# A change to a kernel

A Trainium2 kernel in Tile for eight cores. Each change is traced through the code before it is run; then its result is given, and at the end why.

## The inputs

From the reference program:

~~~python
D_MODEL = 1024
BATCH = 1
SEQ = 2048
DEPTH = 1
N_MIXERS = 2
MEM_LEN = 256
GDN_HEADS = 8
GDN_HEAD_DIM = D_MODEL // GDN_HEADS
GDN_WIDTH = GDN_HEADS * GDN_HEAD_DIM
CONV_WIDTH = 4
CHUNK = 64
DIFF_HEADS = 8
DIFF_HEAD_DIM = D_MODEL // (2 * DIFF_HEADS)
DIFF_WIDTH = 2 * DIFF_HEADS * DIFF_HEAD_DIM
Q_BLOCK = 128
MEM_HEADS = 4
MEM_HEAD_DIM = 128
MEM_WIDTH = MEM_HEADS * MEM_HEAD_DIM
D_FF = 4 * D_MODEL
ALPHA = (2.0 * DEPTH) ** 0.25
BETA_INIT = (8.0 * DEPTH) ** -0.25
LN_EPS = 1e-5
RMS_EPS = 1e-6
GDN_IN = 4 * GDN_WIDTH + 2 * GDN_HEADS + MEM_WIDTH
DIFF_IN = 3 * DIFF_WIDTH + MEM_WIDTH
GDN_CAT = GDN_WIDTH + MEM_WIDTH
DIFF_CAT = DIFF_WIDTH + MEM_WIDTH
kernel_name = 'hybrid_gdn_diffattn_memxattn_deepnorm'
_drawn_inputs = setup_float32
def setup_float32(seed: int = 0) -> dict:
    key = jax.random.key(0)
    ks = iter(jax.random.split(key, 40))
    nrm = lambda shape, s: jax.random.normal(next(ks), shape, jnp.float32) * s
    gain = lambda n: 1.0 + nrm((n,), 0.02)
    bias = lambda n: nrm((n,), 0.02)
    d = D_MODEL
    inp = {}
    inp['x'] = nrm((BATCH, SEQ, d), 1.0)
    inp['mem'] = nrm((BATCH, MEM_LEN, d), 1.0)
    inp['mem_ln_g'] = gain(d)
    inp['mem_ln_b'] = bias(d)
    inp['w_mem_kv'] = nrm((d, 2 * MEM_WIDTH), d ** -0.5)
    inp['l0_w_in'] = nrm((d, GDN_IN), d ** -0.5)
    inp['l0_conv_w'] = nrm((CONV_WIDTH, 3 * GDN_WIDTH), CONV_WIDTH ** -0.5)
    inp['l0_a_log'] = jnp.log(jax.random.uniform(next(ks), (GDN_HEADS,), jnp.float32, 1.0, 16.0))
    dt = jnp.exp(jax.random.uniform(next(ks), (GDN_HEADS,), jnp.float32, math.log(1e-3), math.log(1e-1)))
    inp['l0_dt_bias'] = dt + jnp.log(-jnp.expm1(-dt))
    inp['l0_gate_norm_w'] = gain(GDN_HEAD_DIM)
    inp['l0_w_out'] = nrm((GDN_CAT, d), GDN_CAT ** -0.5 * BETA_INIT)
    inp['l0_ln1_g'] = gain(d)
    inp['l0_ln1_b'] = bias(d)
    inp['l0_w_ff1'] = nrm((d, D_FF), d ** -0.5)
    inp['l0_w_ff2'] = nrm((D_FF, d), D_FF ** -0.5 * BETA_INIT)
    inp['l0_ln2_g'] = gain(d)
    inp['l0_ln2_b'] = bias(d)
    inp['l1_w_in'] = nrm((d, DIFF_IN), d ** -0.5)
    inp['l1_lambda_q1'] = nrm((DIFF_HEAD_DIM,), 0.1)
    inp['l1_lambda_k1'] = nrm((DIFF_HEAD_DIM,), 0.1)
    inp['l1_lambda_q2'] = nrm((DIFF_HEAD_DIM,), 0.1)
    inp['l1_lambda_k2'] = nrm((DIFF_HEAD_DIM,), 0.1)
    inp['l1_subln_w'] = gain(2 * DIFF_HEAD_DIM)
    inp['l1_w_out'] = nrm((DIFF_CAT, d), DIFF_CAT ** -0.5 * BETA_INIT)
    inp['l1_ln1_g'] = gain(d)
    inp['l1_ln1_b'] = bias(d)
    inp['l1_w_ff1'] = nrm((d, D_FF), d ** -0.5)
    inp['l1_w_ff2'] = nrm((D_FF, d), D_FF ** -0.5 * BETA_INIT)
    inp['l1_ln2_g'] = gain(d)
    inp['l1_ln2_b'] = bias(d)
    return inp
def setup_float32(seed=0):
    import zlib
    import numpy as np
    out = dict(_drawn_inputs(seed))
    spreads = {}
    factors = {'mem_ln_g': 8.0,
     'mem_ln_b': 29.39,
     'l0_gate_norm_w': 26.736,
     'l0_ln1_g': 2.709,
     'l0_ln1_b': 2.8,
     'l0_ln2_g': 8.084,
     'l0_ln2_b': 8.148}
    for name, (base, spread) in spreads.items():
        noise = np.random.default_rng([zlib.crc32(name.encode()), seed]).standard_normal(out[name].shape)
        drawn = base * np.exp(spread * noise) if base else spread * noise
        out[name] = __import__('jax').numpy.asarray(drawn.astype(out[name].dtype))
    for name, factor in factors.items():
        out[name] = (out[name] * factor).astype(out[name].dtype)
    return out
def setup_inputs():
    return {k: jnp.asarray(v).astype(jnp.bfloat16) for k, v in setup_float32(0).items()}
~~~

## The kernel

This version passes the check below.

~~~python
import numpy as np
import concourse.bass as bass
import concourse.tile as tile
from concourse import mybir
from concourse.replica_groups import get_cc_xor_peer_info
from concourse.kernels.custom_comms.mesh import (
    tile_mesh_allgather_device,
    tile_mesh_alltoall_device,
)
F32 = mybir.dt.float32
BF = mybir.dt.bfloat16
ALU = mybir.AluOpType
ACTF = mybir.ActivationFunctionType
AX = mybir.AxisListType
ALPHA = 2.0 ** 0.25
GROUPS = [list(range(8))]
def input_shard_spec():
    return {}
def _consts():
    p = np.arange(128)
    c64 = np.arange(64)
    loc = p % 64
    blk = p // 64
    c = {}
    c["ident"] = np.eye(128)
    c["gt"] = ((p[:, None] > p[None, :]) & (blk[:, None] == blk[None, :])) * 1.0
    c["le"] = ((p[:, None] <= p[None, :]) & (blk[:, None] == blk[None, :])) * 1.0
    c["blk0"] = np.repeat((blk == 0)[:, None], 128, 1) * 1.0
    c["blk1"] = np.repeat((blk == 1)[:, None], 128, 1) * 1.0
    c["le64"] = (loc[:, None] <= c64[None, :]) * 1.0
    c["lt64n"] = (loc[:, None] < c64[None, :]) * -1.0
    c["eye64"] = (loc[:, None] == c64[None, :]) * 1.0
    for s in (1, 2, 4, 8, 16, 32):
        same = (loc[:, None] // (2 * s)) == (c64[None, :] // (2 * s))
        m = same & ((loc[:, None] % (2 * s)) < s) & ((c64[None, :] % (2 * s)) >= s)
        c["lev%d" % s] = m * 1.0
    return c
MASK_CONSTS = ["gt", "le", "blk0", "blk1"]
BF_CONSTS = ["le64", "lt64n", "ident", "eye64", "lev1", "lev2", "lev4", "lev8", "lev16", "lev32"]
def kernel(tc, ins, outs):
    nc = tc.nc
    V, S, P, T, SP = nc.vector, nc.scalar, nc.gpsimd, nc.tensor, nc.sync
    x = ins["x"][0]
    out = outs[0][0]
    w_in = ins["l0_w_in"].rearrange("(k p) n -> p k n", p=128)
    pid = SP.partition_id()
    from contextlib import ExitStack
    with ExitStack() as es:
        cp = es.enter_context(tc.tile_pool(name="cp", bufs=1))
        sp = es.enter_context(tc.tile_pool(name="sp", bufs=1))
        mp = es.enter_context(tc.tile_pool(name="mp", bufs=1))
        pp = es.enter_context(tc.tile_pool(name="pp", bufs=1, space=bass.MemoryType.PSUM))
        KB = 1024
        def mt_(off, shape, dt, name):
            return mp.tile(shape, dt, offset=int(off * KB), name=name)
        slots = {}
        def region(base, items):
            o = base
            for nm, kb, n in items:
                slots[nm] = [o, kb, n, 0]
                o += kb * n
            return o
        def rot(nm, shape, dt):
            s = slots[nm]
            off = s[0] + s[1] * (s[3] % s[2])
            s[3] += 1
            return mt_(off, shape, dt, nm)
        region(56, [("r0", 4, 1), ("hT", 8, 1), ("x10", 2, 1), ("x1T0", 2, 1), ("yo0", 1, 2)])
        slots["pr"] = [56, 1, 4, 0]
        region(56, [("mem", 4, 1), ("mlT", 4, 1), ("mkv", 4, 1), ("mv", 2, 1), ("mq", 2, 1), ("mine", 0.5, 1)])
        assert region(74, [("xt", 2, 4), ("xT", 8, 2), ("xoT", 2, 2), ("mg", 2, 1), ("mb", 2, 1)]) <= 106
        assert region(106, [("e", 2, 2), ("t1", 1, 2), ("acc", 2, 1), ("wA", 8, 1), ("wmq", 8, 1), ("wkv", 2, 1), ("pre", 1.03125, 6)]) <= 138.25
        GB = 138.25
        gend = region(GB, [
            ("kT", 1, 2), ("qT", 1, 1), ("vT", 1, 1),
            ("gle", 1, 1), ("D", 0.5, 1), ("DnS", 0.5, 2), ("DI", 0.5, 2), ("egr", 1, 2),
            ("kd", 1, 1), ("nkg", 1, 1), ("qd", 1, 1),
            ("nL", 0.5, 1), ("AT", 0.5, 1), ("Cs", 0.5, 6), ("TT", 0.5, 2), ("TM", 0.5, 2), ("Y", 0.5, 2),
            ("zg", 1, 4), ("sqq", 1, 2), ("t2", 1, 3),
            ("kdB", 2, 2), ("AB", 1, 2), ("MT", 2, 2), ("QT", 1, 2), ("vt", 1, 2),
        ])
        region(GB + 32, [("r1", 4, 1), ("x11", 2, 1), ("x1T1", 2, 1), ("yo1", 1, 2)])
        for h in range(2):
            slots["rel%d" % h] = [slots["yo%d" % h][0], 1, 2, 0]
        def psum(tag, bufs, cols=512, dt=F32):
            return pp.tile([128, cols], dt, tag=tag, bufs=bufs, name="ps_" + tag)
        mm_state = {"next": 0, "fix": None}
        def mmps(cols=512, dt=F32):
            b = mm_state["fix"]
            if b is None:
                b = mm_state["next"]
                mm_state["next"] = 1 - b
            return psum("mm%d" % b, 1, cols, dt)
        def on_bank(b, f, *a):
            mm_state["fix"] = b
            f(*a)
            mm_state["fix"] = None
        def fps(cols=512, dt=F32):
            return psum("f", 2, cols, dt)
        def lps(cols=512, dt=F32):
            return psum("l", 2, cols, dt)
        SB = psum("S", 1)
        def tiny(nm, q, n):
            return (psum("o", 1, n) if nm == "p4o" else fps(n))[:]
        cn = _consts()
        import ml_dtypes
        arr = np.concatenate([cn[k] for k in MASK_CONSTS], 1).astype(ml_dtypes.bfloat16)
        tmask = nc.inline_tensor(np.ascontiguousarray(arr), name="cmask")
        cmask = cp.tile([128, arr.shape[1]], BF, name="cmask")
        arrb = np.concatenate([cn[k] for k in BF_CONSTS], 1).astype(ml_dtypes.bfloat16)
        tb = nc.inline_tensor(np.ascontiguousarray(arrb), name="cbf")
        cbf = cp.tile([128, arrb.shape[1]], BF, name="cbf")
        C = {}
        o = 0
        for k in MASK_CONSTS:
            C[k] = cmask[:, o : o + cn[k].shape[1]]
            o += cn[k].shape[1]
        o = 0
        for k in BF_CONSTS:
            C[k] = cbf[:, o : o + cn[k].shape[1]]
            o += cn[k].shape[1]
        SP.dma_start(out=cbf[:], in_=tb[:, :])
        ident = C["ident"]
        xts = {}
        def load_x(q):
            for t in range(4):
                xx = rot("xt", [128, 1024], BF)
                i = q * 4 + t
                (SP if q or t % 2 == 0 else S).dma_start(out=xx[:], in_=x[i * 128 : (i + 1) * 128, :])
                xts[i] = xx
        load_x(0)
        wA = rot("wA", [128, 8, 512], BF)
        def load_wA(j):
            SP.dma_start(out=wA[:, :, j * 128 : (j + 1) * 128], in_=w_in[:, :, bass.ds(pid * 128 + j * 1024, 128)])
        gw = cp.tile([128, 1], BF, name="gw")
        S.dma_start(out=gw[:], in_=ins["l0_gate_norm_w"].rearrange("(p o) -> p o", o=1))
        load_wA(1)
        cw = cp.tile([128, 3, 4], BF, name="cw")
        for j in range(3):
            SP.dma_start(
                out=cw[:, j, :],
                in_=ins["l0_conv_w"][:, bass.ds(pid * 128 + j * 1024, 128)].rearrange("t c -> c t"),
            )
        wab = cp.tile([128, 8, 2], BF, name="wab")
        for j in range(2):
            SP.dma_start(out=wab[:, :, j : j + 1], in_=w_in[:, :, bass.ds(pid + 4096 + 8 * j, 1)])
        sc2 = cp.tile([128, 2], BF, name="sc2")
        SP.dma_start(out=sc2[:, 0:1], in_=ins["l0_a_log"][bass.ds(pid, 1)].partition_broadcast(128))
        SP.dma_start(out=sc2[:, 1:2], in_=ins["l0_dt_bias"][bass.ds(pid, 1)].partition_broadcast(128))
        SP.dma_start(out=cmask[:], in_=tmask[:, :])
        load_wA(0)
        load_wA(2)
        load_wA(3)
        S.preload_act_table_set("exp_and_others")
        ones_b = cp.tile([128, 128], BF, name="ones_b")
        V.memset(ones_b[:], 1.0)
        warm = psum("o", 1, 128)
        for _ in range(24):
            T.matmul(warm[:], lhsT=ones_b[:], rhs=ones_b[:], start=True, stop=True)
        hp = cp.tile([128, 4], F32, name="hp")
        V.memset(hp[:], 0.5)
        hm = cp.tile([128, 4], F32, name="hm")
        V.memset(hm[:], -0.5)
        def after(inst, earlier):
            tc.add_manual_dep(
                inst.ins,
                earlier.ins.name,
                mybir.DependencyInfo(mybir.DependencyClass.NoSync, mybir.DependencyReason.DATA),
                reason="order",
            )
        cwf = cp.tile([128, 12], F32, name="cwf")
        dg = cp.tile([128, 8, 128], BF, name="dg")
        nea = cp.tile([128, 1], F32, name="nea")
        dtb = cp.tile([128, 1], F32, name="dtb")
        hgw = cp.tile([128, 1], F32, name="hgw")
        def setup(prev):
            first = V.tensor_copy(cwf[:], cw[:].rearrange("p a b -> p (a b)"))
            after(first, prev)
            for j in (4, 5, 6, 7, 0, 1, 2, 3):
                (V if j // 4 == 1 else P).tensor_scalar(dg[:, j, :], ident, cwf[:, j : j + 1], None, ALU.mult)
            S.activation(nea[:], sc2[:, 0:1], ACTF.Exp)
            V.tensor_scalar(nea[:], nea[:], -1.0, None, ALU.mult)
            V.tensor_copy(dtb[:], sc2[:, 1:2])
            after(V.tensor_scalar(hgw[:], gw[:], 0.5, None, ALU.mult), prev)
        eye4 = C["eye64"].unsqueeze(1).broadcast_to([128, 4, 64])
        kdBs = [rot("kdB", [128, 4, 2, 128], BF) for _ in range(2)]
        ABs = [rot("AB", [128, 4, 2, 64], BF) for _ in range(2)]
        for i in range(2):
            P.memset(kdBs[i][:], 0.0)
            P.memset(ABs[i][:], 0.0)
        def fl(t):
            return t[:].rearrange("p a b -> p (a b)")
        def silu2(dst, ps):
            e = rot("e", [128, 512], F32)
            S.activation(e[:], ps[:], ACTF.Tanh, scale=0.5)
            V.scalar_tensor_tensor(dst, e[:], 1.0, ps[:], ALU.add, ALU.mult)
        pre = {}
        zgs = {}
        zparts = {}
        z_fill = {}
        abs_ = {}
        xg = {}
        def gather_x():
            own = own_xT(1)
            every = mt_(24, [128, 8, 1024], BF, "xg")
            tile_mesh_allgather_device(tc, every[:], own[:].rearrange("p k c -> p (k c)"), "R p f -> S p R f", replica_groups=GROUPS)
            xg["v"] = every[:].rearrange("p r (k c) -> p r k c", k=8)
        def own_xT(h):
            ps = mmps(1024, BF)
            pv = ps[:].rearrange("p (k c) -> p k c", k=8)
            for k in range(8):
                T.transpose(pv[:, k, :], M["xo"][h][:, k * 128 : (k + 1) * 128], ident)
            M["xoT", h] = rot("xoT", [128, 8, 128], BF)
            S.copy(M["xoT", h][:], pv)
            return M["xoT", h]
        def front(q):
            if q < 2:
                xT = rot("xT", [128, 8, 512], BF)
                def cols_of(k):
                    return xT[:, k, :]
                def tok_of(t, k):
                    return xT[:, k, t * 128 : (t + 1) * 128]
            else:
                def cols_of(k):
                    return xg["v"][:, 4 * (q - 2) : 4 * (q - 2) + 4, k, :]
                def tok_of(t, k):
                    return xg["v"][:, 4 * (q - 2) + t, k, :]
            for t in range(4 if q < 2 else 0):
                ps = mmps(1024, BF)
                pv = ps[:].rearrange("p (k c) -> p k c", k=8)
                for k in range(8):
                    T.transpose(pv[:, k, :], xts[q * 4 + t][:, k * 128 : (k + 1) * 128], ident)
                dst = xT[:, :, t * 128 : (t + 1) * 128]
                if t == 2 and q or q == 0 and t % 2:
                    vcopy = V.tensor_copy(dst, pv)
                else:
                    S.copy(dst, pv)
            if q == 0:
                setup(vcopy)
            pab = tiny("ab", q, 8).rearrange("p (t c) -> p t c", c=2)
            for t in range(4):
                for k in range(8):
                    T.matmul(pab[:, t, :], lhsT=tok_of(t, k), rhs=wab[:, k, :], start=(k == 0), stop=(k == 7))
            ab = sp.tile([128, 4, 2], F32, tag="ab", bufs=2, name="ab")
            V.tensor_copy(ab[:], pab)
            abs_[q] = ab
            def pj_steps(j, ps):
                dst = ps[:] if q < 2 else ps[:].rearrange("p (r c) -> p r c", r=4)
                for k in range(8):
                    yield T.matmul(dst, lhsT=wA[:, k, j * 128 : (j + 1) * 128], rhs=cols_of(k), start=(k == 0), stop=(k == 7))
            def pj(j):
                ps = mmps()
                for _ in pj_steps(j, ps):
                    pass
                return ps
            def z_steps(b):
                ps = psum("mm%d" % b, 1)
                yield from pj_steps(3, ps)
                zgs[q] = rot("zg", [128, 512], BF)
                silu2(zgs[q][:], ps)
            z_fill[q] = z_steps
            def zpart():
                ps = pj(3)
                zgs[q] = rot("zg", [128, 512], BF)
                silu2(zgs[q][:], ps)
            zparts[q] = zpart
            for j in (1, 0, 2):
                ps = pj(j)
                if True:
                    pt = rot("pre", [128, 515], BF)
                    if q == 0:
                        V.memset(pt[:, 0:3], 0.0)
                    else:
                        P.tensor_copy(pt[:, 0:3], pre[q - 1, j][:, 512:515])
                    S.copy(pt[:, 3:], ps[:])
                    pre[q, j] = pt
        def gates(q):
            ab = abs_[q]
            def small(nm, bufs=1):
                return sp.tile([128, 4], F32, tag=nm, bufs=bufs, name=nm)
            y = small("gy")
            V.tensor_scalar(y[:], ab[:, :, 0], dtb[:], None, ALU.add)
            na = small("gna")
            V.tensor_scalar(na[:], y[:], -1.0, None, ALU.mult)
            V.tensor_tensor(na[:], na[:], y[:], ALU.min)
            u = small("ge")
            S.activation(u[:], na[:], ACTF.Exp)
            p1 = small("gp1")
            V.tensor_scalar(p1[:], u[:], 1.0, None, ALU.add)
            l = small("gl")
            V.tensor_tensor(l[:], u[:], u[:], ALU.mult)
            V.scalar_tensor_tensor(l[:], l[:], -0.3068528, u[:], ALU.mult, ALU.add)
            for _ in range(2):
                E = small("gE")
                S.activation(E[:], l[:], ACTF.Exp, scale=-1.0)
                V.tensor_tensor(E[:], E[:], p1[:], ALU.mult)
                V.scalar_tensor_tensor(l[:], l[:], -1.0, E[:], ALU.add, ALU.add)
            V.scalar_tensor_tensor(l[:], y[:], 0.0, l[:], ALU.max, ALU.add)
            g = small("gg", 2)
            V.tensor_scalar(g[:], l[:], nea[:], None, ALU.mult)
            beta = small("beta", 2)
            S.activation(beta[:], ab[:, :, 1], ACTF.Tanh, scale=0.5)
            V.tensor_scalar(beta[:], beta[:], 0.125, 0.125, ALU.mult, ALU.add)
            ghl = sp.tile([128, 2, 4], BF, tag="ghl", bufs=2, name="ghl")
            V.tensor_copy(ghl[:, 0, :], g[:])
            V.tensor_tensor(ghl[:, 1, :], g[:], ghl[:, 0, :], ALU.subtract)
            pc = tiny("pc", q, 16)
            for i, nm in enumerate(["le", "gt", "blk0", "blk1"]):
                for u in range(2):
                    T.matmul(pc[:, i * 4 : (i + 1) * 4], lhsT=C[nm], rhs=ghl[:, u, :], start=(u == 0), stop=(u == 1))
            ec = sp.tile([128, 4, 4], F32, tag="ec", bufs=3, name="ec")
            S.activation(fl(ec), pc, ACTF.Exp)
            gl = rot("gle", [128, 2, 256], BF)
            P.tensor_tensor(
                gl[:].rearrange("p u (t c) -> p (u t) c", c=64),
                C["le64"].unsqueeze(1).broadcast_to([128, 8, 64]),
                ghl[:].rearrange("p u t -> p (u t)").unsqueeze(2).broadcast_to([128, 8, 64]),
                ALU.mult,
            )
            pd = fps(256)
            for u in range(2):
                T.matmul(pd[:], lhsT=C["gt"], rhs=gl[:, u, :], start=(u == 0), stop=(u == 1))
            D = rot("D", [128, 4, 64], BF)
            S.activation(fl(D), pd[:], ACTF.Exp)
            DnM = rot("DnS", [128, 4, 64], BF)
            DI = rot("DI", [128, 4, 64], BF)
            P.tensor_tensor(DnM[:], D[:], C["lt64n"].unsqueeze(1).broadcast_to([128, 4, 64]), ALU.mult)
            P.tensor_tensor(DI[:], D[:], C["le64"].unsqueeze(1).broadcast_to([128, 4, 64]), ALU.mult)
            nkg = small("nkgc", 2)
            V.tensor_scalar(nkg[:], ec[:, 0, :], -1.0, None, ALU.mult)
            def mk_egr():
                egr = rot("egr", [128, 4, 2, 64], BF)
                pr = fps()
                for a in range(2):
                    for u in range(2):
                        T.matmul(pr[:, a * 256 : a * 256 + 256], lhsT=C["blk%d" % a], rhs=gl[:, u, :], start=(u == 0), stop=(u == 1))
                S.activation(egr[:].rearrange("p t a b -> p a t b"), pr[:].rearrange("p (a t b) -> p a t b", a=2, b=64), ACTF.Exp)
                return egr
            return dict(ec=ec, mk_egr=mk_egr, DnM=DnM, DI=DI, nkg=nkg, beta=beta)
        GA = {}
        def gA(q):
            def conv_silu(j):
                a = rot("qT kT vT".split()[j], [128, 512], BF)
                if j == 2:
                    acc = rot("acc", [128, 512], F32)
                    V.tensor_scalar(acc[:], pre[q, j][:, 3:515], cwf[:, 11:12], None, ALU.mult)
                    for w in range(3):
                        V.scalar_tensor_tensor(acc[:], pre[q, j][:, w : w + 512], cwf[:, 8 + w : 9 + w], acc[:], ALU.mult, ALU.add)
                    silu2(a[:], acc)
                    return a
                ps = fps()
                for w in range(4):
                    T.matmul(ps[:], lhsT=dg[:, j * 4 + w, :], rhs=pre[q, j][:, w : w + 512], start=(w == 0), stop=(w == 3))
                silu2(a[:], ps)
                return a
            kT = conv_silu(1)
            G = gates(q)
            pK = fps(256)
            for t in range(4):
                for a in range(2):
                    cs = slice(t * 128 + a * 64, t * 128 + a * 64 + 64)
                    T.matmul(pK[a * 64 : a * 64 + 64, t * 64 : t * 64 + 64], lhsT=kT[:, cs], rhs=kT[:, cs], start=True, stop=True)
            sq = rot("t1", [128, 512], BF)
            V.tensor_tensor(sq[:], kT[:], kT[:], ALU.mult)
            p4 = tiny("p4k", q, 4)
            for t in range(4):
                T.matmul(p4[:, t : t + 1], lhsT=sq[:, t * 128 : (t + 1) * 128], rhs=ones_b[:, 0:1], start=True, stop=True)
            vsc = sp.tile([128, 4], F32, tag="vsc", bufs=2, name="vsc")
            V.tensor_scalar(vsc[:], p4, 0.25, 1e-6, ALU.mult, ALU.add)
            bet = sp.tile([128, 4], F32, tag="bet", bufs=2, name="bet")
            V.reciprocal(bet[:], vsc[:])
            V.tensor_tensor(bet[:], bet[:], G["beta"][:], ALU.mult)
            P.tensor_tensor(vsc[:], vsc[:], hp[:], ALU.pow)
            bkd = sp.tile([128, 4], F32, tag="bkdc", bufs=2, name="bkdc")
            V.tensor_tensor(bkd[:], G["ec"][:, 1, :], bet[:], ALU.mult)
            betb = bet[:].unsqueeze(2).broadcast_to([128, 4, 64])
            V.tensor_tensor(G["DnM"][:], G["DnM"][:], betb, ALU.mult)
            P.tensor_tensor(G["DI"][:], G["DI"][:], betb, ALU.mult)
            nL = rot("nL", [128, 4, 64], BF)
            V.tensor_tensor(nL[:], pK[:].rearrange("p (a b) -> p a b", b=64), G["DnM"][:], ALU.mult)
            qT = conv_silu(0)
            sqq = rot("sqq", [128, 512], BF)
            S.activation(sqq[:], qT[:], ACTF.Square, scale=0.128)
            pQ = fps(256)
            for t in range(4):
                for a in range(2):
                    cs = slice(t * 128 + a * 64, t * 128 + a * 64 + 64)
                    T.matmul(pQ[a * 64 : a * 64 + 64, t * 64 : t * 64 + 64], lhsT=kT[:, cs], rhs=qT[:, cs], start=True, stop=True)
            AT = rot("AT", [128, 4, 64], BF)
            V.tensor_tensor(AT[:], pQ[:].rearrange("p (a b) -> p a b", b=64), G["DI"][:], ALU.mult)
            pk = fps(512, BF)
            for t in range(4):
                T.transpose(pk[:, t * 128 : (t + 1) * 128], kT[:, t * 128 : (t + 1) * 128], ident)
            kd = rot("kd", [128, 4, 128], BF)
            nkg = rot("nkg", [128, 4, 128], BF)
            pk3 = pk[:].rearrange("p (a b) -> p a b", a=4)
            V.tensor_tensor(kd[:], pk3, bkd[:].unsqueeze(2).broadcast_to([128, 4, 128]), ALU.mult)
            V.tensor_tensor(nkg[:], pk3, G["nkg"][:].unsqueeze(2).broadcast_to([128, 4, 128]), ALU.mult)
            vT = conv_silu(2)
            pv = fps(512, BF)
            for t in range(4):
                T.transpose(pv[:, t * 128 : (t + 1) * 128], vT[:, t * 128 : (t + 1) * 128], ident)
            vt = rot("vt", [128, 4, 128], BF)
            V.tensor_tensor(vt[:], pv[:].rearrange("p (a b) -> p a b", a=4), vsc[:].unsqueeze(2).broadcast_to([128, 4, 128]), ALU.mult)
            egr = G["mk_egr"]()
            qd = rot("qd", [128, 512], BF)
            P.tensor_tensor(qd[:], qT[:], egr[:].rearrange("p a b c -> p (a b c)"), ALU.mult)
            GA[q] = dict(G=G, vt=vt, sqq=sqq, nL=nL, AT=AT, kd=kd, nkg=nkg, qd=qd)
        def gL(q, filler=(), n1=2, n2=2):
            filler = iter(filler)
            def fill(n, prev):
                for u in range(n):
                    i = next(filler, None)
                    if i is None:
                        return
                    if u == 0:
                        after(i, prev)
            A = GA[q]
            nL, AT, kd, nkg, qd = A["nL"], A["AT"], A["kd"], A["nkg"], A["qd"]
            Cs = {}
            for s in (1, 2, 4, 8, 16, 32):
                Cs[s] = rot("Cs", [128, 4, 64], BF)
                (V if s < 4 else P).tensor_tensor(Cs[s][:], nL[:], C["lev%d" % s].unsqueeze(1).broadcast_to([128, 4, 64]), ALU.mult)
            def mm64(ps, L, R):
                for t in range(4):
                    for a in range(2):
                        r = slice(a * 64, a * 64 + 64)
                        last = T.matmul(ps[r, t * 64 : t * 64 + 64], lhsT=L[r, t, :], rhs=R(r, t), start=True, stop=True)
                return last
            TT = rot("TT", [128, 4, 64], BF)
            V.tensor_tensor(TT[:], Cs[1][:], eye4, ALU.add)
            pX = lps(256)
            mm64(pX, TT, lambda r, t: C["eye64"][r, :])
            TM = rot("TM", [128, 4, 64], BF)
            S.copy(fl(TM), pX[:])
            for s in (2, 4, 8, 16, 32):
                pX = lps(256)
                cT = TM
                last = mm64(pX, Cs[s], lambda r, t: cT[r, t, :])
                fill(n1, last)
                Y = rot("Y", [128, 4, 64], BF)
                V.tensor_tensor(Y[:], pX[:].rearrange("p (a b) -> p a b", b=64), eye4, ALU.add)
                pT = lps(256)
                last = mm64(pT, TT, lambda r, t: Y[r, t, :])
                TM2 = rot("TM", [128, 4, 64], BF)
                S.copy(fl(TM2), pT[:])
                if s < 32:
                    pT2 = lps(256)
                    cTT = TT
                    last = mm64(pT2, Y, lambda r, t: cTT[r, t, :])
                    TT = rot("TT", [128, 4, 64], BF)
                    V.tensor_copy(fl(TT), pT2[:])
                fill(n2, last)
                TM = TM2
            for _ in filler:
                pass
            kdB, AB = kdBs[q % 2], ABs[q % 2]
            pf = lps()
            for t in range(4):
                for a in range(2):
                    r = slice(a * 64, a * 64 + 64)
                    T.matmul(pf[r, t * 128 : t * 128 + 128], lhsT=TM[r, t, :], rhs=kd[r, t, :], start=True, stop=True)
            pf3 = pf[:].rearrange("p (a b) -> p a b", a=4)
            S.copy(kdB[0:64, :, 0, :], pf3[0:64])
            V.tensor_copy(kdB[64:128, :, 1, :], pf3[64:128])
            pf = lps(256)
            mm64(pf, TM, lambda r, t: AT[r, t, :])
            pf3 = pf[:].rearrange("p (a b) -> p a b", a=4)
            S.copy(AB[0:64, :, 0, :], pf3[0:64])
            V.tensor_copy(AB[64:128, :, 1, :], pf3[64:128])
            MT = rot("MT", [128, 8, 128], BF)
            QT = rot("QT", [128, 8, 64], BF)
            for t in range(4):
                pm = lps(384)
                T.matmul(pm[:, 0:256], lhsT=nkg[:, t, :], rhs=kdB[:, t, :, :].rearrange("p a b -> p (a b)"), start=True, stop=True)
                T.matmul(pm[:, 256:384], lhsT=nkg[:, t, :], rhs=AB[:, t, :, :].rearrange("p a b -> p (a b)"), start=True, stop=True)
                S.copy(MT[:, 2 * t : 2 * t + 2, :].rearrange("p a b -> p (a b)"), pm[:, 0:256])
                V.tensor_tensor(QT[:, 2 * t : 2 * t + 2, :].rearrange("p a b -> p (a b)"), pm[:, 256:384], qd[:, t * 128 : t * 128 + 128], ALU.add)
            A.update(MT=MT, QT=QT, kdB=kdB, AB=AB)
        st = {"S": None}
        oT = {}
        og = {}
        def gB(q):
            A = GA[q]
            G, vt, MT, QT, kdB, AB = A["G"], A["vt"], A["MT"], A["QT"], A["kdB"], A["AB"]
            if q % 2 == 0:
                og[q // 2] = sp.tile([128, 8, 128], BF, tag="ogt", name="ogt")
            ogt = og[q // 2]
            po = psum("o", 1)
            for i in range(8):
                t, a = i // 2, i % 2
                oc = po[:, i * 64 : i * 64 + 64]
                Sp = st["S"]
                first = Sp is None
                sl = (q * 8 + i) % 3
                pS = SB[:, sl * 128 : sl * 128 + 128]
                T.matmul(pS, lhsT=kdB[:, t, a, :], rhs=vt[:, t, :], start=True, stop=first)
                if not first:
                    T.matmul(pS, lhsT=MT[:, i, :], rhs=Sp[:], start=False, stop=True)
                Sn = sp.tile([128, 128], BF, tag="Sst", bufs=3, name="Sst")
                if first:
                    V.tensor_copy(Sn[:], pS)
                else:
                    V.scalar_tensor_tensor(Sn[:], Sp[:], G["ec"][:, 2 + a, t : t + 1], pS, ALU.mult, ALU.add)
                T.matmul(oc, lhsT=vt[:, t, :], rhs=AB[:, t, a, :], start=True, stop=first)
                if not first:
                    T.matmul(oc, lhsT=Sp[:], rhs=QT[:, i, :], start=False, stop=True)
                st["S"] = Sn
            sq = rot("t2", [128, 512], BF)
            S.activation(sq[:], po[:], ACTF.Square)
            oz = rot("t2", [128, 512], BF)
            V.tensor_tensor(oz[:], po[:], zgs[q][:], ALU.mult)
            p4 = tiny("p4o", q, 4)
            for t in range(4):
                cs = slice(t * 128, t * 128 + 128)
                T.matmul(p4[:, t : t + 1], lhsT=A["sqq"][:, cs], rhs=ones_b[:, 0:1], start=True, stop=False)
                T.matmul(p4[:, t : t + 1], lhsT=sq[:, cs], rhs=ones_b[:, 0:1], start=False, stop=True)
            ro = sp.tile([128, 4], F32, tag="ro", bufs=2, name="ro")
            V.tensor_scalar(ro[:], p4, 1.0 / 128, 5.12e-10, ALU.mult, ALU.add)
            P.tensor_tensor(ro[:], ro[:], hm[:], ALU.pow)
            dgo = rot("t2", [128, 4, 128], BF)
            V.tensor_tensor(dgo[:], ident.unsqueeze(1).broadcast_to([128, 4, 128]), ro[:].unsqueeze(2).broadcast_to([128, 4, 128]), ALU.mult)
            p2 = psum("o", 1)
            T.matmul(p2[:], lhsT=ones_b[:], rhs=fl(dgo), start=True, stop=True)
            n = q % 2
            V.scalar_tensor_tensor(ogt[:, n * 4 : n * 4 + 4, :].rearrange("p a b -> p (a b)"), oz[:], hgw[:], p2[:], ALU.mult, ALU.mult)
            if n == 1:
                oa = sp.tile([128, 8, 128], BF, tag="oa", name="oa")
                tile_mesh_alltoall_device(tc, oa[:], ogt[:], replica_groups=GROUPS)
                oT[q // 2] = oa
        def layer_norm(r, g, b, dst):
            stt = sp.tile([128, 2, 6], F32, tag="bst", bufs=2, name="bst")
            for i in range(2):
                V.bn_stats(stt[:, i, :], r[:, i * 512 : (i + 1) * 512])
            ag = sp.tile([128, 2], F32, tag="bag", bufs=2, name="bag")
            V.bn_aggr(ag[:], stt[:].rearrange("p a b -> p (a b)"))
            rs = sp.tile([128, 1], F32, tag="brs", bufs=2, name="brs")
            V.tensor_scalar(rs[:], ag[:, 1:2], 1e-5, None, ALU.add)
            P.tensor_tensor(rs[:], rs[:], hm[:, 0:1], ALU.pow)
            nm = sp.tile([128, 1], F32, tag="bnm", bufs=2, name="bnm")
            V.tensor_scalar(nm[:], ag[:, 0:1], rs[:], -1.0, ALU.mult, ALU.mult)
            for i in range(2):
                c = slice(i * 512, (i + 1) * 512)
                d = dst[i][:] if isinstance(dst, list) else dst[:, c]
                S.activation(d, r[:, c], ACTF.Identity, bias=nm[:], scale=rs[:])
                V.tensor_tensor(d, d, g[:, c], ALU.mult)
                V.tensor_tensor(d, d, b[:, c], ALU.add)
        mT = {}
        M = {}
        bc = {}
        def bload(t, n):
            SP.dma_start(out=t[:], in_=ins[n][:].partition_broadcast(128))
            return t
        M["xo"] = [None, None]
        def load_xo(h):
            t = sp.tile([128, 1024], BF, tag="xo%d" % h, name="xo")
            SP.dma_start(out=t[:], in_=x[bass.ds(pid * 128 + h * 1024, 128), :])
            M["xo"][h] = t
        def load_mem():
            M["mem"] = rot("mem", [128, 2, 1024], BF)
            SP.dma_start(out=M["mem"][:], in_=ins["mem"][0].rearrange("(t p) d -> p t d", p=128))
            M["g"] = bload(rot("mg", [128, 1024], BF), "mem_ln_g")
            M["b"] = bload(rot("mb", [128, 1024], BF), "mem_ln_b")
            M["wkv"] = rot("wkv", [128, 8, 128], BF)
            SP.dma_start(out=M["wkv"][:], in_=ins["w_mem_kv"].rearrange("(k p) n -> p k n", p=128)[:, :, bass.ds(pid * 128, 128)])
            M["wmq"] = rot("wmq", [128, 8, 512], BF)
            SP.dma_start(out=M["wmq"][:], in_=w_in[:, :, 4112:4624])
            for n in ["l0_ln1_g", "l0_ln1_b", "l0_ln2_g", "l0_ln2_b"]:
                bc[n] = bload(cp.tile([128, 1024], BF, tag="bc_" + n, name="bc_" + n), n)
        def memory1():
            mem = M["mem"]
            for i in range(2):
                layer_norm(mem[:, i, :], M["g"], M["b"], mem[:, i, :])
            mlT = rot("mlT", [128, 8, 256], BF)
            for i in range(2):
                ps = mmps(1024, BF)
                pv = ps[:].rearrange("p (k c) -> p k c", k=8)
                for k in range(8):
                    T.transpose(pv[:, k, :], mem[:, i, k * 128 : (k + 1) * 128], ident)
                S.copy(mlT[:, :, i * 128 : (i + 1) * 128], pv)
            ps = mmps(256)
            for k in range(8):
                T.matmul(ps[:], lhsT=M["wkv"][:, k, :], rhs=mlT[:, k, :], start=(k == 0), stop=(k == 7))
            mine = rot("mine", [128, 256], BF)
            S.copy(mine[:], ps[:])
            mkv = rot("mkv", [128, 8, 256], BF)
            tile_mesh_allgather_device(tc, mkv[:], mine[:], "R p f -> S p R f", replica_groups=GROUPS)
            M["mkv"] = mkv
            mark = mt_(0, [128, 8], BF, "mark")
            SP.dma_start(out=mark[:], in_=mkv[:, 0, 0:8])
        def memory2():
            mkv = M["mkv"]
            mv = rot("mv", [128, 2, 4, 128], BF)
            ps = mmps(1024, BF)
            pv = ps[:].rearrange("p (m d c) -> p m d c", m=2, d=4)
            for m in range(2):
                for d in range(4):
                    T.transpose(pv[:, m, d, :], mkv[:, 4 + d, m * 128 : (m + 1) * 128], ident)
            S.copy(mv[:].rearrange("p m d c -> p (m d c)"), ps[:])
            M["mv"] = mv
        def mq_steps(b):
            mq = rot("mq", [128, 4, 256], BF)
            for d in range(0, 4, 2):
                ps = psum("mm%d" % b, 1)
                for i in range(2):
                    for h in range(2):
                        for k in range(8):
                            yield T.matmul(
                                ps[:, i * 256 + h * 128 : i * 256 + h * 128 + 128],
                                lhsT=M["wmq"][:, k, (d + i) * 128 : (d + i + 1) * 128],
                                rhs=M["xoT", h][:, k, :],
                                start=(k == 0),
                                stop=(k == 7),
                            )
                S.copy(mq[:, d : d + 2, :].rearrange("p a b -> p (a b)"), ps[:])
            M["mq"] = mq
        def memory3():
            mkv, mv, mq = M["mkv"], M["mv"], M["mq"]
            sc = 128.0 ** -0.5
            for h in range(2):
                mt = sp.tile([128, 4, 128], BF, tag="mT%d" % h, name="mT")
                mT[h] = mt
                for dd in range(2):
                    ps = mmps()
                    p3 = ps[:].rearrange("p (a b) -> p a b", a=2)
                    for i in range(2):
                        T.matmul(p3[:, i, :], lhsT=mq[:, dd * 2 + i, h * 128 : (h + 1) * 128], rhs=mkv[:, dd * 2 + i, :], start=True, stop=True)
                    mx = sp.tile([128, 2], F32, tag="mx", bufs=2, name="mx")
                    V.tensor_reduce(mx[:], p3, axis=AX.X, op=ALU.max)
                    V.tensor_scalar(mx[:], mx[:], -sc, None, ALU.mult)
                    pr = rot("pr", [128, 2, 256], BF)
                    sm = sp.tile([128, 2], F32, tag="sm", bufs=2, name="sm")
                    for i in range(2):
                        S.activation(pr[:, i, :], p3[:, i, :], ACTF.Exp, bias=mx[:, i : i + 1], scale=sc, accum_out=sm[:, i : i + 1])
                    V.reciprocal(sm[:], sm[:])
                    for i in range(2):
                        V.tensor_scalar(pr[:, i, :], pr[:, i, :], sm[:, i : i + 1], None, ALU.mult)
                    pt = mmps(512, BF)
                    for i in range(2):
                        for m in range(2):
                            T.transpose(pt[:, (i * 2 + m) * 128 : (i * 2 + m + 1) * 128], pr[:, i, m * 128 : (m + 1) * 128], ident)
                    prT = rot("pr", [128, 4, 128], BF)
                    S.copy(fl(prT), pt[:])
                    pmt = mmps(256)
                    for i in range(2):
                        d = dd * 2 + i
                        for m in range(2):
                            T.matmul(pmt[:, i * 128 : (i + 1) * 128], lhsT=mv[:, m, d, :], rhs=prT[:, i * 2 + m, :], start=(m == 0), stop=(m == 1))
                    V.tensor_copy(mt[:, dd * 2 : dd * 2 + 2, :].rearrange("p a b -> p (a b)"), pmt[:])
        W = {"f1": [], "f2": []}
        f1v = ins["l0_w_ff1"].rearrange("(k p) n -> p k n", p=128)
        f2v = ins["l0_w_ff2"].rearrange("(k p) n -> p k n", p=128)
        def load_wout():
            W["wout"] = mt_(0, [128, 12, 1024], BF, "wout")
            SP.dma_start(out=W["wout"][:], in_=ins["l0_w_out"].rearrange("(k p) n -> p k n", p=128))
        def load_f1(i):
            for q in range(2):
                c = 2 * i + q
                t = mt_([74, 24][i] + 16 * q, [128, 8, 1024], BF, "f1")
                SP.dma_start(out=t[:], in_=f1v[:, :, c * 1024 : (c + 1) * 1024])
                W["f1"].append(t)
        def load_f2(i):
            for q in range(4):
                t = mt_([106, GB][i] + 8 * q, [128, 4, 1024], BF, "f2")
                SP.dma_start(out=t[:], in_=f2v[:, 16 * i + 4 * q : 16 * i + 4 * q + 4, :])
                for u in range(4):
                    W["f2"].append(t[:, u, :])
        BB = {}
        last_out = {}
        def stageB1(h):
            bps = fps if h else mmps
            oa, mt, xo = oT[h], mT[h], M["xo"][h]
            r = rot("r%d" % h, [128, 1024], F32)
            for n in range(2):
                c = slice(n * 512, (n + 1) * 512)
                ps = bps()
                for k in range(12):
                    kk = (k + 8) % 12
                    l = mt[:, kk - 8, :] if kk >= 8 else oa[:, kk, :]
                    last_out[h] = T.matmul(ps[:], lhsT=l, rhs=W["wout"][:, kk, c], start=(k == 0), stop=(k == 11))
                V.scalar_tensor_tensor(r[:, c], xo[:, c], ALPHA, ps[:], ALU.mult, ALU.add)
            x1 = rot("x1%d" % h, [128, 1024], BF)
            layer_norm(r, bc["l0_ln1_g"], bc["l0_ln1_b"], x1)
            x1T = rot("x1T%d" % h, [128, 8, 128], BF)
            ps = bps(1024, BF)
            for k in range(8):
                T.transpose(ps[:, k * 128 : (k + 1) * 128], x1[:, k * 128 : (k + 1) * 128], ident)
            S.copy(fl(x1T), ps[:])
            BB[h] = (x1, x1T)
        hTs = {}
        r2s = {}
        def ff1(h, lo, hi):
            x1, x1T = BB[h]
            if lo == 0:
                hTs[h] = rot("hT", [128, 32, 128], BF)
            hT = hTs[h]
            for f in range(lo, hi):
                ps = mmps()
                for j in range(4):
                    for k in range(8):
                        T.matmul(ps[:, j * 128 : (j + 1) * 128], lhsT=W["f1"][f // 2][:, k, (f % 2 * 4 + j) * 128 : (f % 2 * 4 + j + 1) * 128], rhs=x1T[:, k, :], start=(k == 0), stop=(k == 7))
                rl = rot("rel%d" % h, [128, 512], BF)
                S.activation(rl[:], ps[:], ACTF.Relu)
                V.tensor_tensor(hT[:, f * 4 : f * 4 + 4, :].rearrange("p a b -> p (a b)"), rl[:], rl[:], ALU.mult)
        def cols(h):
            return [(0, 512), (512, 1024)] if h == 0 else [(0, 512), (512, 768), (768, 1024)]
        def ff2(h, half, prev=None):
            hT = hTs[h]
            if half == 0:
                r2s[h] = [lps(), lps()] if h == 0 else [lps(), lps(256), mmps(256)]
            for n, (lo, hi) in enumerate(cols(h)):
                for k in range(16 * half, 16 * half + 16):
                    i = T.matmul(r2s[h][n][:], lhsT=hT[:, k, :], rhs=W["f2"][k][:, lo:hi], start=(k == 0), stop=(k == 31))
                    if prev is not None and k == 16 * half:
                        after(i, prev)
        def last_norm(r, st_parts, g, b, yo):
            ag = sp.tile([128, 2], F32, tag="bag", bufs=2, name="bag")
            V.bn_aggr(ag[:], st_parts)
            rs = sp.tile([128, 1], F32, tag="brs", bufs=2, name="brs")
            V.tensor_scalar(rs[:], ag[:, 1:2], 1e-5, None, ALU.add)
            P.tensor_tensor(rs[:], rs[:], hm[:, 0:1], ALU.pow)
            nm = sp.tile([128, 1], F32, tag="bnm", bufs=2, name="bnm")
            V.tensor_scalar(nm[:], ag[:, 0:1], -1.0, None, ALU.mult)
            V.scalar_tensor_tensor(r[:, 0:512], r[:, 0:512], nm[:], g[:, 0:512], ALU.add, ALU.mult)
            V.scalar_tensor_tensor(yo[0][:], r[:, 0:512], rs[:], b[:, 0:512], ALU.mult, ALU.add)
            nm2 = sp.tile([128, 1], F32, tag="bnm2", bufs=1, name="bnm2")
            P.tensor_tensor(nm2[:], nm[:], rs[:], ALU.mult)
            S.activation(yo[1][:], r[:, 512:1024], ACTF.Identity, bias=nm2[:], scale=rs[:])
            V.tensor_tensor(yo[1][:], yo[1][:], g[:, 512:1024], ALU.mult)
            V.tensor_tensor(yo[1][:], yo[1][:], b[:, 512:1024], ALU.add)
        def finish(h):
            x1, pss = BB[h][0], r2s[h]
            r2 = rot("r%d" % h, [128, 1024], F32)
            cl = cols(h)
            stt = sp.tile([128, 3, 6], F32, tag="bst3", bufs=1, name="bst3") if h else None
            for n, (lo, hi) in enumerate(cl):
                V.scalar_tensor_tensor(r2[:, lo:hi], x1[:, lo:hi], ALPHA, pss[n][:], ALU.mult, ALU.add)
                if h:
                    V.bn_stats(stt[:, n, :], r2[:, lo:hi])
            yo = [rot("yo%d" % h, [128, 512], BF) for _ in range(2)]
            if h:
                last_norm(r2, stt[:].rearrange("p a b -> p (a b)"), bc["l0_ln2_g"], bc["l0_ln2_b"], yo)
            else:
                layer_norm(r2, bc["l0_ln2_g"], bc["l0_ln2_b"], yo)
            lands = [mt_([0, 24][h] + 8 * n, [128, 8, 512], BF, "land%d%d" % (h, n)) for n in range(2)]
            with tc.collective(replica_groups=GROUPS, shared_outs=[t[:] for t in lands], sems=2, alternate_barrier_sems=True) as c:
                for arm in tc.SwitchCoreId([mybir.EngineType.Pool], n=128):
                    rank = arm.logical % 8
                    peer = get_cc_xor_peer_info(arm.logical, rank)
                    for n in range(2):
                        c.remote_dma(
                            lands[n][:, rank, :],
                            yo[n][:],
                            remote_sem=c.sems[n],
                            pid=peer.peer_pid,
                            routing_id=peer.peer_routing_id,
                            dma_engine_mask=peer.peer_dma_mask,
                        )
                    if rank == 0:
                        total = sum(get_cc_xor_peer_info(arm.logical + i, i).peer_dma_mask.bit_count() for i in range(8))
                        for n in range(2):
                            c.wait_inc(c.sems[n], total, acquire=[lands[n][:]])
            with tc.If(pid == 0):
                for n in range(2):
                    for i in range(2):
                        SP.dma_start(
                            out=out[h * 1024 + i * 512 : h * 1024 + (i + 1) * 512, n * 512 : (n + 1) * 512].rearrange("(r p) d -> p r d", p=128),
                            in_=lands[n][:, 4 * i : 4 * i + 4, :],
                        )
        front(0)
        load_x(1)
        load_xo(1)
        gA(0)
        load_mem()
        load_xo(0)
        front(1)
        gather_x()
        own_xT(0)
        zparts[0]()
        memory1()
        gL(0, mq_steps(1), 6, 6)
        gA(1)
        gB(0)
        load_wout()
        gL(1)
        on_bank(1, memory2)
        on_bank(0, front, 2)
        on_bank(1, memory3)
        on_bank(0, zparts[1])
        load_f1(0)
        gB(1)
        gA(2)
        on_bank(0, front, 3)
        gL(2, z_fill[2](0))
        gA(3)
        on_bank(1, stageB1, 0)
        on_bank(0, zparts[3])
        load_f1(1)
        load_f2(0)
        gB(2)
        gL(3)
        ff1(0, 0, 4)
        gB(3)
        load_f2(1)
        ff1(0, 4, 8)
        ff2(0, 0)
        stageB1(1)
        ff2(0, 1, last_out[1])
        finish(0)
        ff1(1, 0, 8)
        ff2(1, 0)
        ff2(1, 1)
        finish(1)
~~~

## The check

Each version is built for the chip and then run in the instruction-level simulator with its race detector on. The run must end, and the outputs must be finite and agree with the reference within bounds. A version can fail by a data race, a semaphore race, a deadlock, NaN or inf, wrong values, a read of memory that it has not written, or a refusal by the build. The simulator fills memory that was never written with NaN and refuses most reads of bytes that still belong to an earlier tile. Tile gives a tile its slot at its first write; tiles of one tag take their slots in the order in which the code first writes them, while other ready work may be reordered; a deadlock over slots is found when the kernel is built.

## Change 1, to the kernel above

~~~diff
--- before.py
+++ after.py
@@ -614,10 +614,10 @@
                             )
                 S.copy(mq[:, d : d + 2, :].rearrange("p a b -> p (a b)"), ps[:])
             M["mq"] = mq
-        def memory3():
+        def memory3(h):
             mkv, mv, mq = M["mkv"], M["mv"], M["mq"]
             sc = 128.0 ** -0.5
-            for h in range(2):
+            if True:
                 mt = sp.tile([128, 4, 128], BF, tag="mT%d" % h, name="mT")
                 mT[h] = mt
                 for dd in range(2):
@@ -785,7 +785,7 @@
         gL(1)
         on_bank(1, memory2)
         on_bank(0, front, 2)
-        on_bank(1, memory3)
+        on_bank(1, memory3, 0)
         on_bank(0, zparts[1])
         load_f1(0)
         gB(1)
@@ -797,6 +797,7 @@
         on_bank(0, zparts[3])
         load_f1(1)
         load_f2(0)
+        on_bank(1, memory3, 1)
         gB(2)
         gL(3)
         ff1(0, 0, 4)
~~~

### Trace

1. The diff, in order.
   - `def memory3(h)` now takes `h`, and `for h in range(2)` becomes `if True`. It touches `mT[h]`, `pr`, `mx`, `sm` and the `mm` banks.
   - `on_bank(1, memory3, 0)` stays at the old place, for h=0 only.
   - `on_bank(1, memory3, 1)` is added after `load_f2(0)`, so h=1 runs after `on_bank(1, stageB1, 0)`, `zparts[3]` and the loads. It reads `mkv`, `mv`, `mq`; writes `mT1`, four `pr` tiles, and PSUM tag `mm1`.

2. Call mechanics. `on_bank` sets `fix`, calls `f(*a)`, and clears it, so `memory3(1)` gets h=1 and all its `mmps` tiles carry tag `mm1`, `bufs=1`. The `h` loop variable was used in the tag `"mT%d" % h`, in `mT[h]` and in `mq[:, dd*2+i, h*128:...]`; all three now use the argument. Names resolve and shapes are unchanged.

3. Who needs `mT[1]`? `stageB1(1)` reads `mt = mT[1]`, called after `ff2(0, 0)`, later than the new call. `stageB1(0)` reads `mT[0]`, made by the early call. No missing name.

4. SBUF addresses, in KiB. The second `region(56, ...)` gives `mem` 56-60, `mlT` 60-64, `mkv` 64-68, `mv` 68-70, `mq` 70-72, `mine` 72-72.5. `pr` has four slots of 1 at 56, 57, 58, 59. The first `region(56, ...)` gives `r0` 56-60, `hT` 60-68, `x10` 68-70, `x1T0` 70-72, `yo0` 72-74. So `x10` lies exactly on `mv`, `x1T0` exactly on `mq`, and `r0` on all `pr` slots. Before the change, every read of `mv` and `mq` preceded `stageB1(0)` in the code.

5. `pr` rotation: each `memory3` call makes 2 per `dd`, so h=0 takes 56, 57, 58, 59 and h=1 takes the same again. In the new order the h=1 tiles follow `r0`, which is read last by `layer_norm(r, ..., x1)`.

6. What must `x10` wait for? Its first write is `S.activation(d, r[:, c], ACTF.Identity, ...)` in `layer_norm`. The bytes 68-70 belong to `mv` until `mv` is released, and a tile's release depends on all its accessors. The accessors now include `T.matmul(pmt[...], lhsT=mv[:, m, d, :], ...)` of `memory3(1)`. Hence x10's write waits for h=1's last `pmt` matmul at dd=1.

7. Could `memory3(1)` simply run first, ahead of `stageB1(0)`? Test against tag `mm1`. In code order `stageB1(0)` takes `mm1` tiles: n=0, n=1, then `bps(1024, BF)` for the transposes. `memory3(1)` follows with `ps` (dd=0), `pt`, `pmt`, then the same for dd=1. Tiles of one tag get first writes in code order, and there is a single buffer. So the first score matmul of h=1 comes only after `T.transpose(ps[...], x1[...], ident)` has filled the third tile and `S.copy(fl(x1T), ps[:])` has read it. `zparts[3]` is on `mm0` and gives no way round.

8. Follow it. The transposes read `x1`, which needs x10's slot. The slot needs `mv` released. The release needs the h=1 `pmt` matmuls. These need `mm1` after the transposes. That is a closed cycle on any reordering the tag rule allows.

9. A second cycle: `S.copy(fl(x1T), ps[:])` writes 70-72 and waits for `mq`, whose last readers are the h=1 score matmuls. Those need `mm1`, held by the very `ps` that this copy must read. It closes alone, without `pr`.

10. Could the failure be a stale read instead? If `x10` were allowed to overwrite `mv`, the h=1 matmuls would read another tile's data. The passing order already overlays `r0` on `mem` and relies on the release wait, so the wait is what meets first, and the stale read is never reached.

11. Other places. `hT` at 60-68 lies on `mkv`, but is first written in `ff1(0, 0, 4)`, after the new call. `load_f1(1)` writes 24-56 and `load_f2(0)` 106-138; neither meets 56-72. Operands and engines are unchanged.

12. Weighing: steps 8 and 9 are certain on every schedule with in-order first writes on `mm1`, and the scheduler meets them when it gives out slots. A stale read ranks behind. The forecast is a slot deadlock at the build.

Verdict before the run: it deadlocks (chance of passing: 3 in 100).

### Result

The version deadlocked.

~~~text
concourse.bass_interp.DeadlockException: Deadlock detected!
Tile land00_3219 (needed by I-3223, InstRemoteDMABroadcastHostgenTriggerAnt from kernel.py::746) is waiting for a slot of tag 'offset=0 bytes=8192 bufs=1 align_bytes=32' of pool 'mp' (bufs=1); live tiles on the bytes of that tag's free slots: wout_1219.
Tile land01_3220 (needed by I-3223, InstRemoteDMABroadcastHostgenTriggerAnt from kernel.py::746) is waiting for a slot of tag 'offset=8192 bytes=8192 bufs=1 align_bytes=32' of pool 'mp' (bufs=1); live tiles on the bytes of that tag's free slots: wout_1219.
Tile x10_2301 (needed by I-2312, InstActivation from kernel.py::545) is waiting for a slot of tag 'offset=69632 bytes=2048 bufs=1 align_bytes=32' of pool 'mp' (bufs=1); all of that tag's slots are held by mv_1444.
If the tiles on a line above must be live at the same time, raise bufs= for their tag or give some of them another tag.
If tiles on the same bytes must be live at the same time, give one of them other bytes, for example with offset= or a larger ring window.
Core 0, ins I-2313, InstTensorTensor from kernel.py::546 deadlocked waiting for instruction I-2312, InstActivation from kernel.py::545 to complete in instruction I-2313
Core 0, ins I-2314, InstTensorTensor from kernel.py::547 deadlocked waiting for instruction I-2313, InstTensorTensor from kernel.py::546 to complete in instruction I-2314
Core 0, ins I-2316, InstTensorTensor from kernel.py::546 deadlocked waiting for instruction I-2315, InstActivation from kernel.py::545 to complete in instruction I-2316
Core 0, ins I-2317, InstTensorTensor from kernel.py::547 deadlocked waiting for instruction I-2316, InstTensorTensor from kernel.py::546 to complete in instruction I-2317
Core 0, ins I-2320, InstMatmult from kernel.py::687 deadlocked waiting for instruction I-2314, InstTensorTensor from kernel.py::547 to complete in instruction I-2320
[cut]
~~~

## Trying a fix

Steps 6 to 8 found it: I-2312 needs x10_2301 at offset 69632, 68 KiB, held by mv_1444. The two `land` tiles wait on wout_1219, behind the stalled stageB1(0). The added call's place set it off. Moving it before stageB1(0) frees `mv` and `mq` and keeps the split.

~~~diff
--- before.py
+++ after.py
@@ -794,9 +794,9 @@
         gL(2, z_fill[2](0))
         gA(3)
+        on_bank(1, memory3, 1)
         on_bank(1, stageB1, 0)
         on_bank(0, zparts[3])
         load_f1(1)
         load_f2(0)
-        on_bank(1, memory3, 1)
         gB(2)
         gL(3)
~~~

All h=1 reads of `mv`, `mq` and `mkv` now precede `r0`, `x10`, `x1T0` and `hT` in the code, and its `mm1` tiles precede those of `stageB1(0)`, so both cycles open. Between the two `memory3` calls nothing takes `mm1` or writes 56 to 72 KiB: `wout` ends at 24, `xg` at 40, and `load_f1(0)` starts at 74. The four `pr` slots rotate as before. A hidden second fault looks unlikely. Chance of passing: 95 in 100.

The patched version passed the check.

The run confirms the prediction (the patched version was not run on a chip). The patch cures the fault: the h=1 readers finish without waiting for any tile of `stageB1(0)`. Most of the delay is kept, behind `gB(1)`, `gA(2)`, `front(3)`, `gL(2)` and `gA(3)`. Given up is the place behind `stageB1(0)`, `zparts[3]`, `load_f1(1)` and `load_f2(0)`; the `mm1` tiles of `stageB1(0)` now follow h=1's. The try's account of `wout_1219` needs one correction: the matmuls of `stageB1(0)` that read `wout` come before the stalled `layer_norm`. What keeps `wout` live is `stageB1(1)`, whose matmuls also read `mT[1]`, which the blocked h=1 call never makes. Another place to mend is the fixed offsets of `mv`, `mq` and `pr`.

## Why change 1 failed

Two rules meet. The check's text gives the first: a tile takes its slot at its first write, in code order within a tag. With `bufs=1` on `mm1`, h=1 therefore queues behind `stageB1(0)`. The second is that a tile placed by offset waits for the last use of the tiles written earlier on its bytes, so `x10` waits for h=1's reads of `mv`. The message prints the wait of `x10` on `mv`; the wait on `mm1` is not in its printed part and follows from the code. Before the change, both halves of `memory3` preceded `stageB1(0)`, so both waits ran the same way.

On a chip. The build stops while the instructions are being ordered, so no program exists and nothing reaches a chip.

The trace in hindsight. The forecast was right. Steps 6 to 8 decided it, and they hold: the reader of `mv` and the order on `mm1` pull in opposite directions.

The result settles step 10's question: the slot wait comes first, not a stale read. Step 9's second ring, `x1T0` on `mq`, follows from the code but does not appear in the printed part of the message. Step 5 holds the makings of a third ring that the trace did not close: h=1's `pr` tiles wait for the last read of `r0`, that read is in the activations that write `x10`, and `x10` waits for h=1's `pmt` matmuls, which read `prT`. A second buffer for `mm1` alone would therefore not have cured the fault. In the patched version `mq` keeps its bytes, and that ring is gone because the h=1 score matmuls come before `stageB1(0)`.

To carry over. When a call is moved later past another that writes tiles at fixed offsets, list which of its inputs lie under those tiles, and check whether the moved call must also wait for the other call, through the slots of a shared tag (here the single buffer of `mm1`), through bytes that its own tiles share with that call's, or through data. Two such waits in opposite directions are a deadlock if they form a closed cycle, as here, where each needs work that comes behind the other.
